# A change to a kernel

A Trainium2 kernel in raw Bass for eight cores. Each change is traced through the code before it is run; then its result is given, and at the end why.

## The inputs

From the reference program:

~~~python
D_MODEL = 1024
BATCH = 8
SEQ = 2048
DEPTH = 2
GRID_W = 64
CTX_LEN = 256
ROPE_THETA = 10000.0
EPS = 1e-6
Q_BLOCK = 128
MLA_HEADS = 8
MLA_Q_RANK = 256
MLA_KV_RANK = 128
MLA_NOPE = 64
MLA_ROPE = 32
MLA_V = 64
MLA_QK = MLA_NOPE + MLA_ROPE
NA_HEADS = 8
NA_HEAD_DIM = 64
NA_ROWS_MAX = 8
NA_COLS = 16
NA_DIM = NA_HEADS * NA_HEAD_DIM
GQA_HEADS = 8
GQA_KV_HEADS = 2
GQA_HEAD_DIM = 64
GQA_WINDOW = 128
DIFF_HEADS = 4
DIFF_HEAD_DIM = 64
FFN_HIDDEN = -(-8 * D_MODEL // (3 * 256)) * 256
EVEN_IN = [MLA_Q_RANK, MLA_KV_RANK, MLA_ROPE, NA_DIM, NA_DIM, NA_DIM]
EVEN_MIX = MLA_HEADS * MLA_V + NA_DIM
ODD_IN = [GQA_HEADS * GQA_HEAD_DIM, GQA_KV_HEADS * GQA_HEAD_DIM, GQA_KV_HEADS * GQA_HEAD_DIM,
          DIFF_HEADS * 2 * DIFF_HEAD_DIM, DIFF_HEADS * 2 * DIFF_HEAD_DIM, DIFF_HEADS * 2 * DIFF_HEAD_DIM]
ODD_MIX = GQA_HEADS * GQA_HEAD_DIM + DIFF_HEADS * 2 * DIFF_HEAD_DIM
def setup_inputs(seed: int = 0) -> dict:
    key = jax.random.key(seed)
    keys = list(jax.random.split(key, 48))
    def nrm(shape, s):
        return jax.random.normal(keys.pop(), shape, jnp.float32) * s
    def gain(n):
        return 1.0 + nrm((n,), 0.02)
    d = D_MODEL
    inp = {}
    inp['x'] = nrm((BATCH, SEQ, d), 1.0)
    inp['c'] = nrm((BATCH, d), 1.0)
    inp['ctx'] = nrm((BATCH, CTX_LEN, d), 1.0)
    inp['c_ctx'] = nrm((d,), 1.0)
    inp['l0_ada_w'] = nrm((d, 6 * d), 0.5 * d ** -0.5)
    inp['l0_ada_b'] = nrm((6 * d,), 0.02)
    inp['l0_norm1_g'] = gain(d)
    inp['l0_norm2_g'] = gain(d)
    inp['l0_w_in'] = nrm((d, sum(EVEN_IN)), d ** -0.5)
    inp['l0_mla_qa_g'] = gain(MLA_Q_RANK)
    inp['l0_mla_w_uq'] = nrm((MLA_Q_RANK, MLA_HEADS * MLA_QK), MLA_Q_RANK ** -0.5)
    inp['l0_mla_kva_g'] = gain(MLA_KV_RANK)
    inp['l0_mla_w_ukv'] = nrm((MLA_KV_RANK, MLA_HEADS * (MLA_NOPE + MLA_V)), MLA_KV_RANK ** -0.5)
    inp['l0_mla_qn_g'] = gain(MLA_QK)
    inp['l0_mla_kn_g'] = gain(MLA_QK)
    inp['l0_na_qn_g'] = gain(NA_HEAD_DIM)
    inp['l0_na_kn_g'] = gain(NA_HEAD_DIM)
    inp['l0_na_rpb'] = nrm((NA_HEADS, 2 * NA_ROWS_MAX - 1, 2 * NA_COLS - 1), 0.1)
    inp['l0_w_out'] = nrm((EVEN_MIX, d), EVEN_MIX ** -0.5)
    inp['l0_ffn_w_gate'] = nrm((d, FFN_HIDDEN), d ** -0.5)
    inp['l0_ffn_w_up'] = nrm((d, FFN_HIDDEN), d ** -0.5)
    inp['l0_ffn_w_down'] = nrm((FFN_HIDDEN, d), FFN_HIDDEN ** -0.5)
    inp['l1_ada_w'] = nrm((d, 6 * d), 0.5 * d ** -0.5)
    inp['l1_ada_b'] = nrm((6 * d,), 0.02)
    inp['l1_norm1_g'] = gain(d)
    inp['l1_norm2_g'] = gain(d)
    inp['l1_w_in'] = nrm((d, sum(ODD_IN)), d ** -0.5)
    inp['l1_gqa_qn_g'] = gain(GQA_HEAD_DIM)
    inp['l1_gqa_kn_g'] = gain(GQA_HEAD_DIM)
    inp['l1_gqa_sink'] = nrm((GQA_HEADS,), 0.5)
    inp['l1_diff_qn_g'] = gain(DIFF_HEAD_DIM)
    inp['l1_diff_kn_g'] = gain(DIFF_HEAD_DIM)
    inp['l1_diff_lq1'] = nrm((DIFF_HEAD_DIM,), 0.1)
    inp['l1_diff_lk1'] = nrm((DIFF_HEAD_DIM,), 0.1)
    inp['l1_diff_lq2'] = nrm((DIFF_HEAD_DIM,), 0.1)
    inp['l1_diff_lk2'] = nrm((DIFF_HEAD_DIM,), 0.1)
    inp['l1_diff_subln_g'] = gain(2 * DIFF_HEAD_DIM)
    inp['l1_w_out'] = nrm((ODD_MIX, d), ODD_MIX ** -0.5)
    inp['l1_ffn_w_gate'] = nrm((d, FFN_HIDDEN), d ** -0.5)
    inp['l1_ffn_w_up'] = nrm((d, FFN_HIDDEN), d ** -0.5)
    inp['l1_ffn_w_down'] = nrm((FFN_HIDDEN, d), FFN_HIDDEN ** -0.5)
    return inp
~~~

## The kernel

This version passes the check below. Parts that the changes do not touch are left out, as marked.

~~~python
import numpy as np
import concourse.bass as bass
import concourse.mybir as mybir
from concourse.bass_utils import run_bass_kernel_spmd
from concourse.alu_op_type import AluOpType as ALU
from contextlib import ExitStack
F32 = mybir.dt.float32
BF16 = mybir.dt.bfloat16
AF = mybir.ActivationFunctionType
AX = mybir.AxisListType
D = 1024
T = 2304
# ... lines 13 to 19 left out
CH = [(0, 512), (512, 512), (1024, 512), (1536, 512), (2048, 256)]
NOB = 18
PC, _n = {}, 0
for _k, _w in [('n10', 8), ('n20', 8), ('n11', 8), ('n21', 8), ('sub', 1), ('qa', 2), ('kva', 1), ('qnn', 1), ('qnr', 1), ('knn', 1), ('knr', 1),
               ('naq', 1), ('nak', 1), ('gq', 1), ('gk', 1), ('dq', 1), ('dk', 1), ('sink', 4), ('lam', 256), ('b0', 48), ('b1', 48), ('cv', 16)]:
# ... lines 25 to 32 stand in the diff
    def tab(h, rep):
        fr = (10000.0 ** (-np.arange(0, h, 2, dtype=np.float32) / np.float32(h))).astype(np.float32)
        ar = rows.astype(np.float32)[:, None] * fr[None, :]
# ... lines 36 to 39 left out
        return np.ascontiguousarray(np.stack([cos, sin], axis=1).astype(np.float32))
# ... lines 41 to 60 left out
def _view(a, off, dims):
    return bass.AP(a.tensor, a.offset + off, [list(a.ap[0])] + [list(x) for x in dims])
# ... lines 63 to 69 left out
    def up(self, key):
        assert key not in self.now, key
        self.n += self.step
        self.now[key] = self.n
        return self.step
    def __getitem__(self, key):
        return 1 if self.told is None else self.told[key]
def ring(items, n, base=0):
    return {it: (base + i % n, items[i - n] if i >= n else None) for i, it in enumerate(items)}
# ... lines 79 to 84 left out
def roped(st, it):
    return it[1] < 4 and (it[0] in ('kr', 'qr') or it[0] == 'hd' and st == 'P1')
def proj_items(st):
    o, out = ORD[st], []
# ... lines 89 to 103 stand in the diff
        if st == 'P0b':
            for j in range(4):
                out += [('hd', c, 'nq', j), ('hd', c, 'nk', j)] + v[j]
        else:
            w = [[('gv', c, t)] if t < ntile(c) else [] for t in range(4)]
            out += [('hd', c, 'gk', 0)]
# ... lines 110 to 135 stand in the diff
    out = [(m, 0, N, ()) for m in (16, 17)]
    if c == 4:
        return out
    if kind in ('mla', 'dif'):
# ... lines 140 to 167 left out
    for kind in kinds:
# ... lines 169 to 211 left out
def program(told):
    nc = bass.Bass("TRN2", target_bir_lowering=False)
    es = ExitStack()
    def din(name, shape):
        return nc.dram_tensor(name, list(shape), F32, kind="ExternalInput").ap()
    xin = din("xin", [8, 128, T])
    pcol_d = din("pcol", [128, NPC])
    mats_d = din("mats", [128, NMT])
# ... lines 220 to 225 left out
    ada_d = {l: din(f"ada{l}", [D, 6 * D]) for l in (0, 1)}
# ... lines 227 to 229 left out
    y_out = nc.dram_tensor("y", [8, 128, S], F32, kind="ExternalOutput").ap()
    X = {n: nc.dram_tensor(n, [8, 128, T], F32).ap() for n in ('x_mid0', 'x_l1', 'x_mid1')}
    X['xin'], X['y'] = xin, y_out
    HD = {n: nc.dram_tensor('h_' + n, [8, 128, T], BF16).ap() for n in ('n10', 'n20', 'n11', 'n21')}
# ... lines 234 to 240 stand in the diff
    lamt = sb("lamt", [128, 4])
    es_sink = sb("es_sink", [128, 4])
    subS = sb("subS", [128, 1])
# ... lines 244 to 246 left out
    pb = [ps[:, b * 512:(b + 1) * 512] for b in range(8)]
    pair = [ps[:, s * 1024:(s + 1) * 1024].rearrange("p (a n) -> p a n", a=2) for s in range(2)]
    def at(kb, free, dt=BF16):
        n = int(np.prod(free)) * (2 if dt == F32 else 1)
        o = int(kb * 512)
        assert o + n <= ARN, (kb, free)
        a = arena[:, o:o + n]
        if dt == F32:
            a = a.bitcast(F32)
        if len(free) == 2:
            a = a.rearrange("p (a b) -> p a b", a=free[0])
        elif len(free) == 3:
            a = a.rearrange("p (a b c) -> p a b c", a=free[0], b=free[1])
        return a
# ... lines 261 to 266 stand in the diff
    gq, gk, gv = at(13.5, (4, S)), at(45.5, (T,)), at(125, (18, 192))
    dq, dk, dv = at(29.5, (4, S)), at(99, (4, T)), at(171.5, (18, 512))
    mixA = at(99, (4, T))
    eb = at(125, (8 * 1472,))
# ... lines 271 to 277 stand in the diff
                    kro=[at(168 + 2 * i, (512,), F32) for i in range(2)], A=[at(172 + 2 * i, (512,), F32) for i in range(2)],
                    B=[at(176 + 2 * i, (512,), F32) for i in range(2)], R=[at(180 + 2 * i, (512,), F32) for i in range(4)],
                    cs=[at(188 + 4 * i, (2, 512), F32) for i in range(2)]),
        'P0b': dict(wi=at(153, (8, 1536)), h=[at(63 + 8 * i, (8, 512)) for i in range(2)], sq=[at(79 + i, (512,)) for i in range(6)],
                    R=[at(85 + 2 * i, (512,), F32) for i in range(4)], tab=[at(93, (1472,), F32), at(117, (1472,), F32)]),
        'P1': dict(wi=[at(149 + 4.5 * k, (2304,)) for k in range(5)] + [at(4.5 * k, (2304,)) for k in range(3)],
                   h=[at(56 + 8 * i, (8, 512)) for i in range(2)], sq=[at(50 + i, (512,)) for i in range(6)],
                   qb=[at(146 + i, (512,)) for i in range(2)], R=[at(72 + 2 * i, (512,), F32) for i in range(4)],
                   A=[at(132 + 2 * i, (512,), F32) for i in range(5)], B=[at(142 + 2 * i, (512,), F32) for i in range(2)],
                   cs=[(at(199, (512,), F32), at(201, (512,), F32)), (at(80, (512,), F32), at(190, (512,), F32))]),
# ... lines 288 to 294 stand in the diff
        'A0b': dict(PT=[at(a, (2, 512)) for a in (63, 65, 67, 69, 173, 175)], mixB=[at(71 + 4 * i, (4, 512)) for i in range(2)],
                    rc=[at(79 + 2 * i, (512,), F32) for i in range(2)], x=at(83, (8, 512), F32), h2=at(117, (8, 512)),
                    tmp=[at(193 + 2 * i, (512,), F32) for i in range(2)], R=at(197, (512,), F32), wo=at(177, (8, 1024))),
# ... lines 298 to 318 left out
    def sig(name, step=1):
        sigs[name] = Sig(nc, told, name, step)
        return sigs[name]
    CONST = sig('const', 16)
    MATS = sig('mats', 16)
# ... lines 324 to 330 stand in the diff
    FREE_D = [sig(f'free_d{b}') for b in range(8)]
    END = {n: sig('end_' + n) for n in ('pe', 'act', 'dve', 'pool', 'sp')}
    WGT = {n: sig('w_' + n, 16) for n in ('wi', 'wuq', 'wukv', 'wo', 'wg0', 'wg1', 'wg2', 'wg3', 'wu0', 'wu1', 'wu2', 'wu3', 'wd')}
    XT = sig('xt', 16)
    CS = [sig(f'cs{i}', 16) for i in range(2)]
    HL = [sig(f'hl{i}', 16) for i in range(2)]
    HST = [sig(f'hst{i}', 16) for i in range(2)]
# ... lines 338 to 340 left out
    VFILL = sig('vfill')
    XSQ = sig('xsq')
    SQ = sig('sq')
    QB = sig('qb')
    RS = sig('rs')
    NX = sig('nx')
# ... lines 347 to 352 stand in the diff
    RCD = sig('rcd')
    LND = sig('lnd')
    RCA = sig('rca')
# ... lines 356 to 371 left out
    def slot_of(st, c):
        return ORD[st].index(c) % 2
    def before(st, c, n=2):
        i = ORD[st].index(c)
        return ORD[st][i - n] if i >= n else None
# ... lines 377 to 384 stand in the diff
        return FREE_D[b].h, FREE_D[b][(st,) + it]
    def mix_of(st, g):
        if g[0] == 'dif':
            return MIX.h, MIX[(st,) + g]
        B = pv_bank(st, g)
# ... lines 390 to 400 left out
    def hd_out(it):
        t0, N = CH[it[1]]
# ... lines 403 to 405 left out
    def vout(st, it):
        m = CH[it[1]][0] // 128 + it[2]
        if it[0] == 'gv':
            return _view(gv, m * 192, [[128, 2], [1, 64]]), (2, 64)
        if st == 'P1':
            return dv[:, m, :], None
        v = vv if st == 'P0a' else nv
        return _view(v, m * 768, [[192, 4], [128, 2], [1, 64]]), (4, 2, 64)
    SLOT, PTS, PTP = {}, {}, {}
# ... lines 415 to 429 left out
    def prev_c(st, c, n=1):
# ... lines 431 to 435 left out
        if st in ('F0', 'F1'):
            return ('A0b', ORD['A0b'][-1]) if st == 'F0' else ('A1', ORD['A1'][-1])
        return None
    NX_OF = {'A0b': ('n20', 0, 2), 'A1': ('n21', 1, 2), 'F0': ('n11', 1, 1), 'P0a': ('n10', 0, 1)}
    def mods(st, c):
        _, l, n = NX_OF[st]
        s = 1 if c == 4 else 0
        o = 0 if n == 1 else 24
        return (lambda b: modA[l, n][:, b, s:s + 1]), (lambda b: mod[l][:, o + b, s:s + 1]), MODS[l, n]
    def pe(e):
        held = {}
        def fill(banks, key):
            seen = []
            for b in banks:
                if b in held and held[b] not in seen:
                    seen.append(held[b])
                    e.wait_ge(*freed(*held[b]))
# ... lines 453 to 459 stand in the diff
            q = (st,) + it
            b = PR[st]['q'][it][0]
            sl = slot_of(st, c)
            fill((b,), q)
            if kind in ('cq', 'ckv', 'kr'):
                col = {'cq': 128 * it[2], 'ckv': 256, 'kr': 384}[kind]
                e.wait_ge(WGT['wi'].h, WGT['wi'][st])
                e.wait_ge(H.h, H[st, c])
                for k in range(8):
                    ins = e.matmul(pb[b][:, 0:N], m['wi'][k][:, col:col + 128], m['h'][sl][:, k, 0:N], start=(k == 0), stop=(k == 7))
            elif kind in ('qr', 'qn'):
                col = 512 + it[2] * 128 if kind == 'qr' else it[2] * 128
                e.wait_ge(WGT['wuq'].h, WGT['wuq'][st])
                e.wait_ge(*fin_of(st, ('cq', c, 0)))
                e.wait_ge(*fin_of(st, ('cq', c, 1)))
# ... lines 475 to 496 left out
        def sums(st, it):
# ... lines 498 to 501 left out
            sl = slot_of(st, c)
            if it in PR[st]['ss']:
                b = PR[st]['ss'][it][0]
                sq = lambda i: m['sq'][PR[st]['sq'][i][0]][:, 0:N]
# ... lines 506 to 515 stand in the diff
                    ins = e.matmul(out, mt('one'), sq(it), start=False, stop=True)
                elif kind == 'ckv':
                    ins = e.matmul(out, mt('one'), sq(it), start=True, stop=True)
                elif kind == 'qn':
                    e.matmul(out, mt('blk'), sq(it), start=True, stop=False)
                    ins = e.matmul(out, mt('rs%d' % (it[2] % 2)), sq(('qr', c, it[2] // 2)), start=False, stop=True)
                elif kind == 'kn':
# ... lines 523 to 528 stand in the diff
            if roped(st, it):
                fill((7,), (q, 'rot'))
# ... lines 531 to 533 left out
        def ada(l, s, aw, b, key):
            fill((b,), key)
            e.wait_ge(CT.h, CT['c'])
            for j in range(4):
                for k in range(8):
                    ins = e.matmul(pb[b][:, 2 * j:2 * j + 2], aw[:, k, j * 128:(j + 1) * 128], cTb[:, 2 * k:2 * k + 2], start=(k == 0), stop=(k == 7))
            ins.then_inc(FULL[b].h, FULL[b].up(key))
        def scores(st, s):
# ... lines 542 to 545 left out
            sl = SLOT[key]
# ... lines 547 to 551 left out
            elif s[0] == 'op':
                c = s[1]
                t0, N = CH[c]
# ... lines 555 to 594 left out
        def values(st, s):
# ... lines 596 to 602 left out
            B = pv_bank(st, s[1:4])
# ... lines 604 to 624 left out
        def norm_sum(st, c, b, h):
            N = CH[c][1]
            fill((b,), (st, 'nss', c))
            e.wait_ge(XSQ.h, XSQ[st, c, 7 if st[0] == 'F' else 3])
# ... lines 629 to 631 left out
        for ph, st in enumerate(PHASES):
            begin(e, 'pe', ph)
# ... lines 634 to 642 stand in the diff
                        project(st, seq[i])
                    if i >= 2:
# ... lines 645 to 653 left out
            else:
                l = int(st[1])
                m = FM[l]
                for ci, c in enumerate(ORD[st]):
                    N = CH[c][1]
                    sl = slot_of(st, c)
# ... lines 660 to 673 left out
                    for d in range(8):
                        b = 4 + d % 4
                        fill((b,), (st, 'dn', c, d))
                        for f in range(NF):
                            if d == 0:
                                e.wait_ge(*hidden(st, c, f))
# ... lines 680 to 703 stand in the diff
            if kind in ('v', 'gv'):
                if (st, kind) != ('P1', 'v'):
                    e.wait_ge(VFILL.h, VFILL[st])
                out, shp = vout(st, it)
                src = pb[b]
                if shp == (2, 64):
                    src = src[:, 0:128].rearrange("p (j e) -> p j e", j=2)
                elif shp:
                    src = src.rearrange("p (a j e) -> p a j e", a=4, j=2)
                e.activation(out, src, AF.Copy).then_inc(FREE_A[b].h, FREE_A[b].up(q))
                return
# ... lines 715 to 721 stand in the diff
            else:
                i, pv = r['sq'][it]
                if pv:
                    pv = ss_of(pv)
                    b2 = r['ss'][pv][0]
                    e.wait_ge(FULL[b2].h, FULL[b2][(st,) + pv, 'ss'])
                e.activation(m['sq'][i][:, 0:N], pb[b][:, 0:N], AF.Square).then_inc(SQ.h, SQ.up(q))
            if roped(st, it):
                i, pv = r['qb'][it]
                if pv:
                    e.wait_ge(FULL[7].h, FULL[7][(st,) + pv, 'rot'])
                g = {'kr': 'knr', 'qr': 'qnr'}.get(kind) or HDOUT[it[2]][1]
                e.activation(m['qb'][i][:, 0:N], pb[b][:, 0:N], AF.Identity, scale=pc(g)).then_inc(QB.h, QB.up(q))
        def roots(st, it):
            r = PR[st]
            if it not in r['ss']:
                return
            kind, c = it[0], it[1]
# ... lines 740 to 751 stand in the diff
            e.activation(R, R, AF.Exp, scale=-0.5).then_inc(RS.h, RS.up(q))
        def step(st, s):
            key = (st,) + s
            m = AM[st]
            if s[0] == 'att':
                _, kind, c, g, i = s
                mk, lo, hi, _ = units(kind, c)[i]
                b = 2 * SLOT[key]
                pv = PTP[key]
                if pv:
                    e.wait_ge(PVD.h, PVD[pv])
# ... lines 763 to 765 left out
        def denominators(st, g):
# ... lines 767 to 770 left out
            B = pv_bank(st, g)
# ... lines 772 to 818 left out
        for ph, st in enumerate(PHASES):
# ... lines 820 to 889 left out
    def dve(e):
        stt = e.scalar_tensor_tensor
        def rope_cos(st, it):
# ... lines 893 to 895 left out
            t0, N = CH[c]
            m = PM[st]
            q = (st,) + it
            sl = slot_of(st, c)
            r = PR[st]
            b = r['q'][it][0]
            ro = roped(st, it)
            if kind == 'kr':
# ... lines 904 to 915 stand in the diff
                e.wait_ge(QB.h, QB[q])
                e.wait_ge(CS[sl].h, CS[sl][st, c])
# ... lines 918 to 921 left out
            ins.then_inc(FREE_D[b].h, FREE_D[b].up(q))
        def rope_sin(st, it):
# ... lines 924 to 929 left out
            i, pv = PR[st]['B'][it]
            if pv:
                e.wait_ge(PC_.h, PC_[(st,) + pv])
            e.wait_ge(FULL[7].h, FULL[7][q, 'rot'])
            e.tensor_tensor(m['B'][i][:, 0:N], pb[7][:, 0:N], m['cs'][slot_of(st, c)][1][:, 0:N], ALU.mult).then_inc(FREE_D[7].h, FREE_D[7].up((q, 'rot')))
# ... lines 935 to 955 stand in the diff
                if c2 is not None:
                    l2 = last_of(st, c2, ('qn',))
                    e.wait_ge(FULL[r['q'][l2][0]].h, FULL[r['q'][l2][0]][(st,) + l2])
                for j in range(2):
                    it2 = ('cq', c, j)
                    b = r['q'][it2][0]
                    stt(m['cqn'][sl][:, j, 0:N], pb[b][:, 0:N], pc('qa', j), R[:, 0:N], ALU.mult, ALU.mult).then_inc(FREE_D[b].h, FREE_D[b].up((st,) + it2))
                return
            if kind == 'ckv':
                if c2 is not None:
                    l2 = last_of(st, c2, ('kn', 'v'))
                    e.wait_ge(FULL[r['q'][l2][0]].h, FULL[r['q'][l2][0]][(st,) + l2])
# ... lines 968 to 973 left out
            elif roped(st, it):
                e.wait_ge(PC_.h, PC_[q])
                e.tensor_tensor(hd_out(it), m['A'][r['A'][it][0]][:, 0:N], R[:, 0:N], ALU.mult).then_inc(FIN.h, FIN.up(q))
                return
# ... lines 978 to 983 stand in the diff
                            _view(pcol[:, :], PC[f'b{l}'] + 4 * s, [[1, 4], [0, 2]]), ALU.add).then_inc(FREE_D[b].h, FREE_D[b].up(key))
            n = {3: 1, 9: 2}.get(s)
            if n:
                e.wait_ge(FREE_D[b].h, FREE_D[b][key])
                o = 8 if n == 1 else 32
                for t in range(2):
                    ins = stt(modA[l, n][:, :, t], mod[l][:, o:o + 8, t], 1.0, pc(f'n{n}{l}', 0, 8), ALU.add, ALU.mult)
                ins.then_inc(MODS.h, MODS.up((l, n)))
        def group(st, g):
            kind, c, h = g
            m = AM[st]
            t0, N = CH[c]
            tok = slice(t0, t0 + N)
            key = (st,) + g
            B = pv_bank(st, g)
# ... lines 999 to 1048 left out
        def mask(st, s):
# ... lines 1050 to 1053 left out
            for x in units(kind, c)[i][3]:
                if kind == 'na':
                    edge, p0, t0, n = x
# ... lines 1057 to 1063 left out
        def stream_norm(st, c, blocks, m):
            N = CH[c][1]
            A, _, ready = mods(st, c)
            e.wait_ge(RS.h, RS[st, 'res', c])
            pv = prior(st, c)
            for b in blocks:
                if b >= 2:
                    e.wait_ge(HB.h, HB[st, c, b - 2])
                elif pv:
                    e.wait_ge(HB.h, HB[pv + (6 + b,)])
                stt(m['tmp'][b % 2][:, 0:N], m['x'][:, b, 0:N], A(b), m['R'][:, 0:N], ALU.mult, ALU.mult).then_inc(NX.h, NX.up((st, c, b)))
        e.wait_ge(CONST.h, CONST['pcol'])
# ... lines 1076 to 1080 left out
        e.tensor_reduce(lamt[:, 0:2], lw[:, 0:128].rearrange("p (a b) -> p a b", a=2), AX.X, ALU.add).then_inc(LAMD.h, LAMD.up('dot'))
# ... lines 1082 to 1084 left out
        e.wait_ge(LAMD.h, LAMD['diff'])
        e.tensor_scalar(lamt[:, 0:1], lamt[:, 1:2], -LAM_INIT, None, ALU.add).then_inc(LAMD.h, LAMD.up('lam'))
        for ph, st in enumerate(PHASES):
# ... lines 1088 to 1101 stand in the diff
                        stream_norm('F0', ORD['F0'][-1], (2 * i - 14, 2 * i - 13), FM[0])
            elif st[0] == 'A':
                steps, late = AT[st]
# ... lines 1105 to 1107 left out
                for k in range(len(steps)):
# ... lines 1109 to 1114 left out
                    if s[0] == 'op':
                        _, c, j = s
# ... lines 1117 to 1149 left out
    def pool(e):
        mine = []
        def alone():
            if mine:
                e.wait_ge(*mine[-1])
        def done(s, key):
            mine.append((s.h, s[key]))
        def rope_sum(st, it):
# ... lines 1158 to 1165 left out
            e.wait_ge(FREE_D[b].h, FREE_D[b][q])
            e.wait_ge(FREE_D[7].h, FREE_D[7][q, 'rot'])
            alone()
            e.tensor_tensor(a[:, 0:N], a[:, 0:N], m['B'][PR[st]['B'][it][0]][:, 0:N], ALU.add).then_inc(PC_.h, PC_.up(q))
            done(PC_, q)
        def finish(st, it):
            kind, c = it[0], it[1]
            t0, N = CH[c]
            tok = slice(t0, t0 + N)
# ... lines 1175 to 1209 stand in the diff
            for b in blocks:
                e.wait_ge(NX.h, NX[st, c, b])
                e.tensor_scalar(h[:, b, 0:N], m['tmp'][b % 2][:, 0:N], Bc(b), None, ALU.add).then_inc(HB.h, HB.up((st, c, b)))
        def weights(dst, src, w, st, n):
            for k in range(n):
                e.dma_start(out=dst[k] if type(dst) is list else dst[:, k, :], in_=src[:, k, :]).then_inc(WGT[w].h, WGT[w].up(st if k == n - 1 else (st, k)))
        def ada(l, s, aw, i):
            src = ada_d[l].rearrange("(k p) n -> p k n", p=128)[:, :, s * 512:(s + 1) * 512]
            for k in range(8):
                e.dma_start(out=aw[:, k, :], in_=src[:, k, :]).then_inc(AW[i].h, AW[i].up((l, s) if k == 7 else (l, s, k)))
        def ffn_weights(l, names, wd):
            wgs = {'wg': wg_d, 'wu': wu_d}
            for w, gi in names:
                f0, n = FG[gi]
# ... lines 1224 to 1236 stand in the diff
            if st == 'P1':
                e.wait_ge(FULL[3].h, FULL[3]['F0', ORD['F0'][-1], NF - 1])
            if st[0] == 'P':
                ones = {'P0a': vv, 'P0b': nv, 'P1': gv}[st]
                e.memset(ones[:, :, 64:128] if st == 'P1' else ones[:, :, :, 64:128], 1.0).then_inc(VFILL.h, VFILL.up(st))
                seq = PR[st]['seq']
# ... lines 1243 to 1288 left out
    def sp(e):
        def chunk(src, c, b0=0, b1=8):
            t0, N = CH[c]
            return src.rearrange("k p t -> p k t")[:, b0:b1, t0:t0 + N]
        def load_x(st, c, x, src):
            e.dma_start(out=x[:, :, 0:CH[c][1]], in_=chunk(src, c)).then_inc(XT.h, XT.up((st, c)))
        def load_h(st, c, h, src):
            sl = slot_of(st, c)
            e.dma_start(out=h[sl][:, :, 0:CH[c][1]], in_=chunk(src, c)).then_inc(HL[sl].h, HL[sl].up((st, c)))
        def store_h(st, c, h, dst):
            sl = slot_of(st, c)
            e.dma_start(out=chunk(dst, c), in_=h[:, :, 0:CH[c][1]]).then_inc(HST[sl].h, HST[sl].up((st, c)))
        def load_cs(st, c):
            if c == 4:
                return
            t0, N = CH[c]
            sl = slot_of(st, c)
            c2 = before(st, c)
            if c2 is not None and c2 < 4:
                lr = [it for it in PR[st]['seq'] if it[1] == c2 and roped(st, it)][-1]
                e.wait_ge(FREE_D[7].h, FREE_D[7][(st,) + lr, 'rot'])
            for j in range(2):
                e.dma_start(out=PM[st]['cs'][sl][j][:, 0:N], in_=cs_d[st][:, j, t0:t0 + N]).then_inc(CS[sl].h, CS[sl].up((st, c) if j else (st, c, 0)))
        e.dma_start(out=pcol[:], in_=pcol_d).then_inc(CONST.h, CONST.up('pcol'))
        for ph, st in enumerate(PHASES):
            begin(e, 'sp', ph)
# ... lines 1315 to 1329 stand in the diff
                m = PM[st]
                tabs = [2, 2, 2, 2, 0] if st == 'P0b' else [0] * 5
                j = 0
                for k, c in enumerate(o):
                    c2 = before(st, c)
# ... lines 1335 to 1421 left out
def build():
    _, told = program({})
    nc, _ = program(told)
    return nc
_CACHE = {}
def _host_inputs(inputs):
# ... lines 1428 to 1431 left out
    pc = np.zeros((128, NPC), np.float32)
# ... lines 1433 to 1448 left out
    col('lam', np.repeat(np.concatenate([g('l1_diff_lq1'), g('l1_diff_lk1'), g('l1_diff_lq2'), g('l1_diff_lk2')])[None, :], 128, 0))
    col('b0', g('l0_ada_b').reshape(48, 128).T)
    col('b1', g('l1_ada_b').reshape(48, 128).T)
# ... lines 1452 to 1458 stand in the diff
    slots = [4 * q + s for q in range(2) for s in (0, 2, 1, 3)]
    uq = g('l0_mla_w_uq').reshape(256, 8, 96)
    wuq = np.concatenate([uq[:, :, 0:64].reshape(256, 512), uq[:, slots, 64:96].reshape(256, 256)], axis=1)
    ukv = g('l0_mla_w_ukv').reshape(128, 8, 128)
    wukv = np.concatenate([ukv[:, :, 0:64].reshape(128, 512), ukv[:, :, 64:128].reshape(128, 512)], axis=1)
# ... lines 1464 to 1487 left out
~~~

## The check

Each version is built for the chip and then run in the instruction-level simulator with its race detector on. The run must end, and the outputs must be finite and agree with the reference within bounds. A version can fail by a data race, a semaphore race, a deadlock, NaN or inf, wrong values, a read of memory that it has not written, or a refusal by the build. The simulator fills memory that was never written with NaN and refuses most reads of bytes that still belong to an earlier tile.

## Change 1, to the kernel above

~~~diff
--- before.py
+++ after.py
@@ -25,8 +25,9 @@
     PC[_k] = _n
     _n += _w
 NPC = _n
-MT = {k: i * 128 for i, k in enumerate(['one', 'blk', 'p64', 'p32', 'rs0', 'rs1', 'triA', 'triB'])}
+MT = {k: i * 128 for i, k in enumerate(['one', 'blk', 'p64', 'p32', 'rs0', 'rs1', 'triA', 'triB', 'b32', 'q0', 'q1'])}
 NMT = 128 * len(MT)
+NMK = 1024
 def _rope_tables():
     pos = np.arange(S)
     rows, cols = pos // GRID_W, pos % GRID_W
@@ -89,15 +90,25 @@
     if st == 'P0a':
         def front(c):
             return [('cq', c, 0), ('cq', c, 1), ('ckv', c, 0), ('kr', c, 0)]
-        out = [('nrm', o[0], 0)] + [('gap', 0, i) for i in range(4)] + front(o[0]) + [('nrm', o[1], 0)]
+        def sq(c):
+            return [('nsq', c, i) for i in range(4)]
+        def nb(c):
+            return [('nb', c, b) for b in range(8)]
+        def mixed(items, others):
+            r = []
+            for i, it in enumerate(items):
+                r += [it] + others[i:i + 1]
+            return r + others[len(items):]
+        out = sq(o[0]) + [('nrm', o[0], 0)] + [('gap', 0, i) for i in range(2)] + nb(o[0]) + [('gap', 0, i) for i in range(2, 5)]
+        out += front(o[0]) + sq(o[1]) + [('nrm', o[1], 0)]
         for k, c in enumerate(o):
             v = [[('v', c, t)] if t < ntile(c) else [] for t in range(4)]
-            out += [('qr', c, 0), ('qn', c, 0), ('qn', c, 1)] + v[0] + [('qr', c, 1), ('qn', c, 2), ('qn', c, 3)]
+            a = [('qr', c, 0), ('qn', c, 0), ('qn', c, 1), ('qp', c, 0)] + v[0] + [('qr', c, 1), ('qn', c, 2), ('qn', c, 3), ('qp', c, 1)] + v[1]
+            out += mixed(a, nb(o[k + 1]) if k + 1 < len(o) else [])
+            out += [('kn', c, 0), ('kn', c, 1), ('kp', c, 0)] + v[2]
             if k + 1 < len(o):
                 out += front(o[k + 1])
-            out += v[1] + [('kn', c, 0), ('kn', c, 1)] + v[2] + [('kn', c, 2), ('kn', c, 3)] + v[3]
-            if k + 2 < len(o):
-                out.append(('nrm', o[k + 2], 0))
+            out += mixed([('kn', c, 2), ('kn', c, 3), ('kp', c, 1)] + v[3], sq(o[k + 2]) + [('nrm', o[k + 2], 0)] if k + 2 < len(o) else [])
         return out
     for c in o:
         v = [[('v', c, t)] if t < ntile(c) else [] for t in range(4)]
@@ -110,26 +121,29 @@
             for j in range(4):
                 out += ([('hd', c, 'gq', j)] if c < 4 else []) + v[j] + ([('hd', c, 'dq', j)] if c < 4 else []) + w[j] + [('hd', c, 'dk', j)]
     return out
+NORM = ('nsq', 'nrm', 'nb', 'gap', 'qp', 'kp')
 def proj_rings(st):
     seq = proj_items(st)
     sel = lambda f: [it for it in seq if f(it)]
     ro = lambda it: roped(st, it)
-    r = dict(seq=seq, q=ring(sel(lambda it: it[0] not in ('nrm', 'gap')), 5))
-    ss = sel(lambda it: it[0] in ('nrm', 'ckv', 'qn', 'kn', 'hd') or it[0] == 'cq' and it[2] == 1)
+    r = dict(seq=seq, q=ring(sel(lambda it: it[0] not in NORM), 5))
+    ss = sel(lambda it: it[0] in ('nrm', 'ckv', 'qn', 'kn', 'qp', 'kp', 'hd') or it[0] == 'cq' and it[2] == 1)
     r['ss'] = ring(ss, 2, 5)
-    r['R'] = ring(ss, 4)
+    r['R'] = ring([it for it in ss if it[0] != 'nrm'], 4)
     r['sq'] = ring(sel(lambda it: it[0] in ('cq', 'ckv', 'qr', 'qn', 'kn', 'hd')), 6)
     r['qb'] = ring(sel(ro), 2)
     r['B'] = ring(sel(ro), 2)
+    r['pk'] = ring(sel(lambda it: it[0] in ('qp', 'kp')), 4)
     r['A'] = ring(sel(lambda it: it[0] == 'qr'), 2) if st == 'P0a' else ring(sel(ro), 5)
-    r['nrm'] = ring(sel(lambda it: it[0] == 'nrm'), 1)
     return r
 PR = {st: proj_rings(st) for st in ('P0a', 'P0b', 'P1')}
 def ss_of(it):
     if it[0] == 'cq':
         return ('cq', it[1], 1)
     if it[0] == 'qr':
-        return ('qn', it[1], 2 * it[2] + 1)
+        return ('qp',) + it[1:]
+    if it[0] in ('qn', 'kn'):
+        return ('qp' if it[0] == 'qn' else 'kp', it[1], it[2] // 2)
     return it
 def units(kind, c):
     N = CH[c][1]
@@ -234,7 +248,7 @@
     def sb(name, shape, dt=F32):
         return es.enter_context(nc.sbuf_tensor(name, list(shape), dt))
     pcol = sb("pcol_s", [128, NPC])
-    mats = sb("mats_s", [128, NMT], BF16)
+    mats = sb("mats_s", [128, NMK], BF16)
     cTb = sb("cTb", [128, 16], BF16)
     mod = {l: sb(f"mod{l}", [128, 48, 2]) for l in (0, 1)}
     modA = {(l, n): sb(f"modA{l}{n}", [128, 8, 2]) for l in (0, 1) for n in (1, 2)}
@@ -261,6 +275,8 @@
     def pc(name, i=0, w=1):
         return pcol[:, PC[name] + i:PC[name] + i + w]
     def mt(name, rows=slice(0, 128)):
+        if MT[name] >= NMK:
+            return PM['P0a']['mq'][rows, MT[name] - NMK:MT[name] - NMK + 128]
         return mats[rows, MT[name]:MT[name] + 128]
     q0, k0, vv = at(0, (8, S + 256)), at(36, (8, T)), at(72, (18, 4, 192))
     nk, nq, nv = at(0, (4, T)), at(18, (4, T)), at(36, (18, 4, 192))
@@ -271,7 +287,7 @@
     ebI = eb[:, 0:8 * 576].rearrange("p (h n) -> p h n", h=8)
     ebE = eb[:, 8 * 576:].rearrange("p (h n) -> p h n", h=8)
     PM = {
-        'P0a': dict(wi=at(99, (8, 512)), wuq=at(107, (2, 768)), wukv=at(110, (1024,)), x=at(112, (8, 512), F32), xsq=at(128, (8, 512)),
+        'P0a': dict(wi=at(99, (8, 512)), wuq=at(107, (2, 768)), wukv=at(110, (1024,)), x=at(112, (8, 512), F32), Rn=at(196, (512,), F32), pk=[at(128 + i, (512,)) for i in range(4)], mq=at(132, (384,)),
                     h=[at(136 + 8 * i, (8, 512)) for i in range(2)], sq=[at(152 + i, (512,)) for i in range(6)],
                     qb=[at(158 + i, (512,)) for i in range(2)], sqkr=[at(160 + i, (512,)) for i in range(2)],
                     cqn=[at(162 + 2 * i, (2, 512)) for i in range(2)], ckvn=[at(166 + i, (512,)) for i in range(2)],
@@ -288,7 +304,7 @@
     }
     PM['P0a']['cs'] = [(a[:, 0, :], a[:, 1, :]) for a in PM['P0a']['cs']]
     PM['P0a']['wi'], PM['P0b']['wi'] = ([PM[n]['wi'][:, k, :] for k in range(8)] for n in ('P0a', 'P0b'))
-    aw0 = [at(36 + 8 * i, (8, 512)) for i in range(4)]
+    aw0 = at(36, (8, 2048))
     AM = {
         'A0a': dict(PT=[at(a, (2, 512)) for a in (117, 119, 121, 123, 193, 195)], rc=[at(125 + 2 * i, (512,), F32) for i in range(2)],
                     aw=[at(129 + 8 * i, (8, 512)) for i in range(3)]),
@@ -324,7 +340,8 @@
     CT = sig('ct')
     LAMD = sig('lamd')
     LAMA = sig('lama')
-    AW = [sig(f'aw{i}', 16) for i in range(4)]
+    AW = [sig(f'aw{i}', 16) for i in range(3)]
+    AWK = [sig(f'awk{k}', 16) for k in range(8)]
     MODS = sig('mods')
     FULL = [sig(f'full{b}') for b in range(8)]
     FREE_A = [sig(f'free_a{b}') for b in range(8)]
@@ -347,6 +364,7 @@
     FIN = sig('fin')
     PC_ = sig('pcsum')
     PF = sig('pf')
+    PK = [sig(f'pk{i}', 16) for i in range(4)]
     H = sig('h')
     PVD = sig('pvd')
     MSK = sig('msk')
@@ -377,8 +395,8 @@
     def last_of(st, c, kinds):
         return [it for it in PR[st]['seq'] if it[0] in kinds and it[1] == c][-1]
     def fin_of(st, it):
-        if it[0] == 'nrm':
-            return NX.h, NX[(st,) + it, 7]
+        if it[0] in ('qp', 'kp'):
+            return PF.h, PF[(st,) + it]
         if it[0] == 'hd' and roped(st, it):
             return FIN.h, FIN[(st,) + it]
         b = PR[st]['q'][it][0]
@@ -453,7 +471,7 @@
                 held[b] = (banks[0], key)
         def project(st, it):
             kind, c = it[0], it[1]
-            if kind in ('nrm', 'gap'):
+            if kind in NORM:
                 return
             t0, N = CH[c]
             m = PM[st]
@@ -506,10 +524,10 @@
                 out = pb[b][:, 0:N]
                 fill((b,), (q, 'ss'))
                 if kind == 'nrm':
-                    e.wait_ge(XSQ.h, XSQ[q])
+                    e.wait_ge(XSQ.h, XSQ[st, c, 3])
                     for k in range(8):
-                        ins = e.matmul(out, mt('one'), m['xsq'][:, k, 0:N], start=(k == 0), stop=(k == 7))
-                else:
+                        ins = e.matmul(out, mt('one'), m['h'][sl][:, k, 0:N], start=(k == 0), stop=(k == 7))
+                elif kind not in ('qp', 'kp'):
                     e.wait_ge(SQ.h, SQ[q])
                 if kind == 'cq':
                     e.matmul(out, mt('one'), sq(('cq', c, 0)), start=True, stop=False)
@@ -523,6 +541,14 @@
                     e.wait_ge(SQ.h, SQ[st, 'kr', c, 0])
                     e.matmul(out, mt('blk'), sq(it), start=True, stop=False)
                     ins = e.matmul(out, mt('one', slice(0, 32)), m['sqkr'][sl][0:32, 0:N], start=False, stop=True)
+                elif kind in ('qp', 'kp'):
+                    n = kind[0] + 'n'
+                    e.matmul(out, mt('q0'), sq((n, c, 2 * it[2])), start=True, stop=False)
+                    e.matmul(out, mt('q1'), sq((n, c, 2 * it[2] + 1)), start=False, stop=False)
+                    if kind == 'qp':
+                        ins = e.matmul(out, mt('b32'), sq(('qr', c, it[2])), start=False, stop=True)
+                    else:
+                        ins = e.matmul(out, mt('one', slice(0, 32)), m['sqkr'][sl][0:32, 0:N], start=False, stop=True)
                 elif kind == 'hd':
                     ins = e.matmul(out, mt('blk'), sq(it), start=True, stop=True)
                 ins.then_inc(FULL[b].h, FULL[b].up((q, 'ss')))
@@ -634,9 +660,14 @@
             if st[0] == 'P':
                 if st == 'P0a':
                     e.wait_ge(MATS.h, MATS['mats'])
-                    for s in range(4):
-                        e.wait_ge(AW[s].h, AW[s][0, s])
-                        ada(0, s, aw0[s], s, (st, 'ada', s))
+                    e.wait_ge(CT.h, CT['c'])
+                    fill((0,), (st, 'ada'))
+                    for k in range(8):
+                        e.wait_ge(AWK[k].h, AWK[k]['w'])
+                        for j in range(16):
+                            ins = e.matmul(pb[0][:, 2 * j:2 * j + 2], aw0[:, k, j * 128:(j + 1) * 128], cTb[:, 2 * k:2 * k + 2],
+                                           start=(k == 0 and j == 0), stop=(k == 7 and j == 15))
+                    ins.then_inc(FULL[0].h, FULL[0].up((st, 'ada')))
                 seq = PR[st]['seq']
                 for i in range(len(seq) + 2):
                     if i < len(seq):
@@ -680,24 +711,28 @@
                             ins = e.matmul(pb[b][:, 0:N], m['wd'][f][:, d * 128:(d + 1) * 128], m['act'][f][:, 0:N], start=(f == 0), stop=(f == NF - 1))
                         ins.then_inc(FULL[b].h, FULL[b].up((st, 'dn', c, d)))
             end(e, 'pe', ph)
-    SSN = {'nrm': D, 'cq': 256, 'ckv': 128, 'qn': 96, 'kn': 96, 'hd': 64}
+    SSN = {'nrm': D, 'cq': 256, 'ckv': 128, 'qn': 96, 'kn': 96, 'qp': 96, 'kp': 96, 'hd': 64}
     def act(e):
         def squares(st, it):
             kind, c = it[0], it[1]
-            if kind == 'gap':
+            if kind in ('nrm', 'nb', 'gap', 'qp', 'kp') or kind == 'v' and st == 'P0a':
                 return
             t0, N = CH[c]
             m = PM[st]
             q = (st,) + it
             sl = slot_of(st, c)
             r = PR[st]
-            if kind == 'nrm':
-                pv = r['nrm'][it][1]
-                if pv:
-                    b = r['ss'][pv][0]
-                    e.wait_ge(FULL[b].h, FULL[b][(st,) + pv, 'ss'])
-                e.wait_ge(XT.h, XT[st, c])
-                e.activation(m['xsq'][:, :, 0:N], m['x'][:, :, 0:N], AF.Square).then_inc(XSQ.h, XSQ.up(q))
+            if kind == 'nsq':
+                c2 = before(st, c)
+                for j in range(it[2] + 1):
+                    e.wait_ge(XT.h, XT[st, c, j])
+                if it[2] == 0:
+                    if c2 is not None:
+                        kr = ('kr', c2, 0)
+                        e.wait_ge(FULL[r['q'][kr][0]].h, FULL[r['q'][kr][0]][(st,) + kr])
+                        e.wait_ge(HST[sl].h, HST[sl][st, c2])
+                bs = slice(2 * it[2], 2 * it[2] + 2)
+                e.activation(m['h'][sl][:, bs, 0:N], m['x'][:, bs, 0:N], AF.Square).then_inc(XSQ.h, XSQ.up(q[:1] + q[2:]))
                 return
             b = r['q'][it][0]
             e.wait_ge(FULL[b].h, FULL[b][q])
@@ -715,7 +750,7 @@
             if kind == 'kr':
                 c2 = before(st, c)
                 if c2 is not None:
-                    l2 = last_of(st, c2, ('kn',))
+                    l2 = last_of(st, c2, ('kp',))
                     b2 = r['ss'][l2][0]
                     e.wait_ge(FULL[b2].h, FULL[b2][(st,) + l2, 'ss'])
                 e.activation(m['sqkr'][sl][0:32, 0:N], pb[b][0:32, 0:N], AF.Square).then_inc(SQ.h, SQ.up(q))
@@ -740,12 +775,17 @@
             N = CH[c][1]
             q = (st,) + it
             b = r['ss'][it][0]
-            i, pv = r['R'][it]
-            R = PM[st]['R'][i][:, 0:N]
+            if kind == 'nrm':
+                R = PM[st]['Rn'][:, 0:N]
+                pv = before(st, c, 1)
+                if pv is not None:
+                    e.wait_ge(NX.h, NX[st, 'nb', pv, 7])
+                pv = None
+            else:
+                i, pv = r['R'][it]
+                R = PM[st]['R'][i][:, 0:N]
             if pv:
                 e.wait_ge(*fin_of(st, pv))
-                if pv[0] in ('qn', 'kn'):
-                    e.wait_ge(PF.h, PF[(st,) + pv])
             e.wait_ge(FULL[b].h, FULL[b][q, 'ss'])
             e.activation(R, pb[b][:, 0:N], AF.Ln, bias=EPS, scale=1.0 / SSN[kind]).then_inc(FREE_A[b].h, FREE_A[b].up((q, 'ss')))
             e.wait_ge(FREE_A[b].h, FREE_A[b][q, 'ss'])
@@ -904,12 +944,12 @@
                 out, g = m['kro'][sl], 'knr'
                 c2 = before(st, c)
                 if c2 is not None:
-                    e.wait_ge(PF.h, PF[(st,) + last_of(st, c2, ('kn',))])
+                    e.wait_ge(PF.h, PF[(st,) + last_of(st, c2, ('kp',))])
             else:
                 i, pv = r['A'][it]
                 out, g = m['A'][i], 'qnr' if kind == 'qr' else HDOUT[it[2]][1]
                 if pv and kind == 'qr':
-                    e.wait_ge(PF.h, PF[st, 'qn', pv[1], 2 * pv[2] + 1])
+                    e.wait_ge(PF.h, PF[(st, 'qp') + pv[1:]])
                 elif pv:
                     e.wait_ge(*fin_of(st, pv))
             if ro:
@@ -935,21 +975,21 @@
         def finish(st, it):
             kind, c = it[0], it[1]
             r = PR[st]
-            if it not in r['ss']:
-                return
             t0, N = CH[c]
-            tok = slice(t0, t0 + N)
             m = PM[st]
             q = (st,) + it
+            if kind == 'nb':
+                A, _, ready = mods(st, c)
+                b = it[2]
+                e.wait_ge(RS.h, RS[st, 'nrm', c, 0])
+                e.wait_ge(MODS.h, ready)
+                stt(m['x'][:, b, 0:N], m['x'][:, b, 0:N], A(b), m['Rn'][:, 0:N], ALU.mult, ALU.mult).then_inc(NX.h, NX.up(q))
+            if it not in r['ss'] or kind in ('nrm', 'qp', 'kp'):
+                return
+            tok = slice(t0, t0 + N)
             sl = slot_of(st, c)
             R = m['R'][r['R'][it][0]]
             e.wait_ge(RS.h, RS[q])
-            if kind == 'nrm':
-                A, _, ready = mods(st, c)
-                e.wait_ge(MODS.h, ready)
-                for b in range(8):
-                    stt(m['x'][:, b, 0:N], m['x'][:, b, 0:N], A(b), R[:, 0:N], ALU.mult, ALU.mult).then_inc(NX.h, NX.up((q, b)))
-                return
             b = r['q'][it][0]
             c2 = before(st, c)
             if kind == 'cq':
@@ -978,6 +1018,15 @@
             else:
                 ins = stt(hd_out(it), pb[b][:, 0:N], pc(HDOUT[it[2]][1]), R[:, 0:N], ALU.mult, ALU.mult)
             ins.then_inc(FREE_D[b].h, FREE_D[b].up(q))
+        def evacuate_v(st, it):
+            if it[0] != 'v' or st != 'P0a':
+                return
+            q = (st,) + it
+            b = PR[st]['q'][it][0]
+            out, _ = vout(st, it)
+            e.wait_ge(VFILL.h, VFILL[st])
+            e.wait_ge(FULL[b].h, FULL[b][q])
+            e.tensor_copy(out, pb[b].rearrange("p (a j e) -> p a j e", a=4, j=2)).then_inc(FREE_D[b].h, FREE_D[b].up(q))
         def modulation(l, s, b, key):
             e.wait_ge(FULL[b].h, FULL[b][key])
             e.tensor_tensor(mod[l][:, 4 * s:4 * s + 4, :], pb[b][:, 0:8].rearrange("p (j t) -> p j t", j=4),
@@ -1088,14 +1137,21 @@
             begin(e, 'dve', ph)
             if st[0] == 'P':
                 if st == 'P0a':
-                    for s in range(4):
-                        modulation(0, s, s, (st, 'ada', s))
+                    e.wait_ge(FULL[0].h, FULL[0][st, 'ada'])
+                    e.tensor_tensor(mod[0][:, 0:16, :], pb[0][:, 0:32].rearrange("p (j t) -> p j t", j=16),
+                                    _view(pcol[:, :], PC['b0'], [[1, 16], [0, 2]]), ALU.add).then_inc(FREE_D[0].h, FREE_D[0].up((st, 'ada')))
+                    e.wait_ge(FREE_D[0].h, FREE_D[0][st, 'ada'])
+                    for t in range(2):
+                        ins = stt(modA[0, 1][:, :, t], mod[0][:, 8:16, t], 1.0, pc('n10', 0, 8), ALU.add, ALU.mult)
+                    ins.then_inc(MODS.h, MODS.up((0, 1)))
                 seq = PR[st]['seq']
                 for i in range(len(seq) + 3):
                     if i < len(seq):
                         rope_cos(st, seq[i])
                     if 2 <= i < len(seq) + 2:
                         rope_sin(st, seq[i - 2])
+                    if 1 <= i <= len(seq):
+                        evacuate_v(st, seq[i - 1])
                     if i >= 3:
                         finish(st, seq[i - 3])
                     if st == 'P1' and 7 <= i < 11:
@@ -1175,35 +1231,30 @@
             m = PM[st]
             q = (st,) + it
             sl = slot_of(st, c)
-            if kind == 'nrm':
+            if kind == 'nb':
                 _, Bc, ready = mods(st, c)
+                b = it[2]
                 e.wait_ge(MODS.h, ready)
-                c2 = before(st, c)
-                if c2 is not None:
-                    kr = ('kr', c2, 0)
-                    e.wait_ge(FULL[PR[st]['q'][kr][0]].h, FULL[PR[st]['q'][kr][0]][(st,) + kr])
-                    e.wait_ge(HST[sl].h, HST[sl][st, c2])
+                e.wait_ge(NX.h, NX[q])
                 alone()
-                for b in range(8):
-                    e.wait_ge(NX.h, NX[q, b])
-                    ins = e.tensor_scalar(m['h'][sl][:, b, 0:N], m['x'][:, b, 0:N], Bc(b), None, ALU.add)
-                ins.then_inc(H.h, H.up((st, c)))
-                done(H, (st, c))
-            elif kind in ('qn', 'kn'):
+                key = (st, c) if b == 7 else (st, c, b)
+                e.tensor_scalar(m['h'][sl][:, b, 0:N], m['x'][:, b, 0:N], Bc(b), None, ALU.add).then_inc(H.h, H.up(key))
+                done(H, key)
+            elif kind in ('qp', 'kp'):
                 R = m['R'][PR[st]['R'][it][0]]
+                i, pv = PR[st]['pk'][it]
+                if pv:
+                    e.wait_ge(PK[i].h, PK[i][(st,) + pv])
                 e.wait_ge(RS.h, RS[q])
-                src = ('qr', c, it[2] // 2) if kind == 'qn' else ('kr', c, 0)
+                src = ('qr', c, it[2]) if kind == 'qp' else ('kr', c, 0)
                 if roped(st, src):
                     e.wait_ge(PC_.h, PC_[(st,) + src])
                 else:
                     e.wait_ge(*freed(PR[st]['q'][src][0], (st,) + src))
-                rp = m['A'][PR[st]['A'][src][0]] if kind == 'qn' else m['kro'][sl]
-                for j in range(2):
-                    r = slice(64 * j + 32 * (it[2] % 2), 64 * j + 32 * (it[2] % 2) + 32)
-                    alone()
-                    key = q if j else (q, 0)
-                    e.tensor_tensor((q0 if kind == 'qn' else k0)[64:96, 2 * it[2] + j, tok], rp[r, 0:N], R[r, 0:N], ALU.mult).then_inc(PF.h, PF.up(key))
-                    done(PF, key)
+                rp = m['A'][PR[st]['A'][src][0]] if kind == 'qp' else m['kro'][sl]
+                alone()
+                e.tensor_tensor(m['pk'][i][:, 0:N], rp[:, 0:N], R[:, 0:N], ALU.mult).then_inc(PF.h, PF.up(q))
+                done(PF, q)
         def stream_shift(st, c, blocks, m, h):
             N = CH[c][1]
             _, Bc, ready = mods(st, c)
@@ -1224,13 +1275,14 @@
                 weights(FM[l][w][gi], wgs[w][l].rearrange("(k p) n -> p k n", p=128)[:, :, f0 * 128:(f0 + n) * 128], f'{w}{gi}', f'F{l}', 8)
             if wd:
                 weights(FM[l]['wd'], wd_d[l].rearrange("(f p) n -> p f n", p=128), 'wd', f'F{l}', NF)
-        e.dma_start(out=mats[:], in_=mats_d).then_inc(MATS.h, MATS.up('mats'))
+        e.dma_start(out=mats[:], in_=mats_d[:, 0:NMK]).then_inc(MATS.h, MATS.up('kept'))
+        e.dma_start(out=PM['P0a']['mq'], in_=mats_d[:, NMK:NMT]).then_inc(MATS.h, MATS.up('mats'))
         for ph, st in enumerate(PHASES):
             begin(e, 'pool', ph)
             win = {l: win_d[l].rearrange("(k p) n -> p k n", p=128) for l in (0, 1)}
             if st == 'P0a':
-                for s in range(4):
-                    ada(0, s, aw0[s], s)
+                for k in range(8):
+                    e.dma_start(out=aw0[:, k, :], in_=ada_d[0][k * 128:(k + 1) * 128, 0:2048]).then_inc(AWK[k].h, AWK[k].up('w'))
                 weights(PM[st]['wi'], win[0][:, :, 0:512], 'wi', st, 8)
                 weights(PM[st]['wuq'], wuq_d.rearrange("(k p) n -> p k n", p=128), 'wuq', st, 2)
                 e.dma_start(out=PM[st]['wukv'], in_=wukv_d).then_inc(WGT['wukv'].h, WGT['wukv'].up(st))
@@ -1315,15 +1367,50 @@
             o = ORD[st]
             if st == 'P0a':
                 m = PM[st]
+                def place(it):
+                    kind, c, j = it
+                    t0, N = CH[c]
+                    i = PR[st]['pk'][it][0]
+                    e.wait_ge(PF.h, PF[(st,) + it])
+                    for n, h in enumerate((0, 2, 1, 3)):
+                        e.dma_start(out=(q0 if kind == 'qp' else k0)[64:96, 4 * j + h, t0:t0 + N], in_=m['pk'][i][32 * n:32 * n + 32, 0:N]
+                                    ).then_inc(PK[i].h, PK[i].up((st,) + it if n == 3 else (st,) + it + (n,)))
+                def load_part(k, j):
+                    t0, N = CH[o[k]]
+                    if k:
+                        e.wait_ge(H.h, H[(st, o[k - 1]) if j == 3 else (st, o[k - 1], 2 * j + 1)])
+                    e.dma_start(out=m['x'][:, 2 * j:2 * j + 2, 0:N], in_=chunk(xin, o[k], 2 * j, 2 * j + 2)).then_inc(XT.h, XT.up((st, o[k], j)))
+                def keep(k):
+                    e.wait_ge(H.h, H[st, o[k]])
+                    store_h(st, o[k], m['h'][slot_of(st, o[k])], HD['n10'])
+                for j in range(4):
+                    load_part(0, j)
+                load_cs(st, o[0])
+                load_cs(st, o[1])
+                for j in range(4):
+                    load_part(1, j)
+                keep(0)
                 for k, c in enumerate(o):
-                    if k:
-                        e.wait_ge(H.h, H[st, o[k - 1]])
-                    load_x(st, c, m['x'], xin)
-                    if k:
-                        store_h(st, o[k - 1], m['h'][slot_of(st, o[k - 1])], HD['n10'])
-                    load_cs(st, c)
-                e.wait_ge(H.h, H[st, o[-1]])
-                store_h(st, o[-1], m['h'][slot_of(st, o[-1])], HD['n10'])
+                    more = k + 2 < len(o)
+                    if more:
+                        load_part(k + 2, 0)
+                    place(('qp', c, 0))
+                    if more:
+                        load_part(k + 2, 1)
+                        load_part(k + 2, 2)
+                    place(('qp', c, 1))
+                    if more:
+                        load_part(k + 2, 3)
+                    if k + 1 < len(o):
+                        keep(k + 1)
+                    place(('kp', c, 0))
+                    if more:
+                        load_cs(st, o[k + 2])
+                    place(('kp', c, 1))
+                for it in PR[st]['pk']:
+                    if it[1] == o[-1]:
+                        i = PR[st]['pk'][it][0]
+                        e.wait_ge(PK[i].h, PK[i][(st,) + it])
                 for c in o[-2:]:
                     e.wait_ge(HST[slot_of(st, c)].h, HST[slot_of(st, c)][st, c])
             elif st[0] == 'P':
@@ -1452,7 +1539,8 @@
     kk = np.arange(128)[:, None]
     mm = np.arange(128)[None, :]
     mats = np.concatenate([np.ones((128, 128)), kk // 64 == mm // 64, kk == (mm ^ 16), kk == (mm ^ 8),
-                           kk // 32 == 2 * (mm // 64), kk // 32 == 2 * (mm // 64) + 1, mm <= kk, kk <= mm], axis=1).astype(np.float32)
+                           kk // 32 == 2 * (mm // 64), kk // 32 == 2 * (mm // 64) + 1, mm <= kk, kk <= mm, kk // 32 == mm // 32,
+                           (kk // 64 == mm // 64) & (mm // 32 % 2 == 0), (kk // 64 == mm // 64) & (mm // 32 % 2 == 1)], axis=1).astype(np.float32)
     w0, w1 = g('l0_w_in'), g('l1_w_in')
     kr = w0[:, 384:416]
     win0 = np.concatenate([w0[:, 0:384], kr, kr, kr, kr, w0[:, 416:]], axis=1)
~~~

### Trace

1. The diff in order.
- `MT` gains `b32`, `q0`, `q1`. `NMK = 1024` splits the resident `mats` from `mq`.
- `proj_items('P0a')` adds `nsq`, `nb`, `qp`, `kp`. `proj_rings` drops `nrm` from the `R` ring and adds a `pk` ring of 4. `ss_of` is retargeted.
- The P0a map drops `xsq` (128..136) and adds `pk` 128..132, `mq` at 132 and `Rn` at 196. `aw0` becomes one buffer at 36.
- `AW` shrinks to 3. `AWK` (8) and `PK` (4) are new.
- PE: the `nrm` sum reads `h`, `qp`/`kp` sums are added, and the ada matmuls go to bank 0 alone.
- ACT: `nsq` squares into `h` two blocks at a time, waiting on `XT[st, c, j]`. `nrm` roots go to `Rn`.
- DVE: `nb` scales per block, `evacuate_v` is added, and there is one modulation.
- Pool: `nb` shift, `qp`/`kp` products into `pk`, two mats DMAs, eight ada DMAs.
- SP: `load_part`, `place`, `keep`.
- Host: three more matrices.

2. Space. `aw0` is 8*2048*2 = 32 KiB, 36..68, the same range as before. `mq` is 768 bytes at 132, below `h` at 136. `pk` ends at 132. `Rn` takes 196..198, and `cs` ends at 188+8 = 196. No P0a buffer printed overlaps another, so this closes.

3. Matrices. `mt('b32')` has offset 1024, so `mq[:, 0:128]`; `q1` ends at 384. `MATS` receives 16 under 'kept' and 16 under 'mats'. PE waits only for `MATS['mats']` = 32, the full total, so both transfers have landed however they interleave. Closed.

4. Ada matmuls. All sixteen j groups write `pb[0][:, 0:32]` with `start=(k == 0 and j == 0)`. The Trainium skill's PSUM page says that a first matmul clears the written-bits of the whole bank for its quadrants, and that later ones overwrite clear columns and add on set ones. At k=0, j=1..15 overwrite; at k=1..7 all add. This is right. Each k has its own `AWK[k]`, so an early row's wait cannot be met by another row's DMA. DVE reads 32 columns after FULL[0].

5. Head order. Matrix `q0` sends heads 0 and 1 of the first qn block to output rows 0-31 and 64-95; `q1` sends the second block's heads 2 and 3 to rows 32-63 and 96-127. The 32-row groups hold heads 0, 2, 1, 3, as `slots` has them, and `place` enumerates `(0, 2, 1, 3)`. The values agree.

6. Reuse of `h` for squares. `nsq` part 0 of chunk o[2] waits for FULL of `kr` of o[0] and `HST[sl][st, c2]`. PE sums read `h` before FULL of `nrm`. ACT roots follow, then DVE `nb` waits RS, and Pool waits `NX[q]` before overwriting `h`. The chain is complete. `Rn` is rewritten only after `NX[st, 'nb', pv, 7]`. Closed.

7. Refill of `x`. `load_part(k, j)` waits for H of block 2j+1 of the earlier chunk, and Pool's shift of that block is the last reader of blocks 2j and 2j+1. For j=3 it waits `H[st, o[k-1]]`, block 7. No write lands on live data.

8. SP order as a deadlock source. At k=0: part 0 of o[2] needs H(o[1], 1), `place(('qp', c, 0))` needs PF, parts 1 and 2 need blocks 3 and 5, and `keep` needs block 7. In `mixed` the nb items of o[1] are interleaved with qr, qn, qp in that order, so blocks 0..3 come by the time of qp 0. Pool's `pk` wait is on the same slot one chunk back, since each chunk has four such items. No cycle appears in the printed lines.

9. `place` semaphores. Four DMAs go to `PK[i]`, and only n=3's total (64 per use) is waited for. The next use of slot i needs PF, and Pool takes that only after waiting for `PK[i]`, so uses never overlap. This closes cleanly.

10. `XT`. It is one semaphore, `XT = sig('xt', 16)`. SP starts with `for j in range(4): load_part(0, j)`; with k=0 there is no wait, so four DMAs are in flight together, each with `.then_inc(XT.h, ...)`. Their told totals are 16, 32, 48, 64. ACT's `nsq` does `for j in range(it[2] + 1): e.wait_ge(XT.h, XT[st, c, j])`. For `nsq` 0 that is a wait for 16 on a semaphore that four unordered DMAs are raising. Can increments other than part 0's meet it?

11. The Trainium skill's DMA page says that each participating engine posts its own +1 and that completion is not FIFO per issuing engine. It also says that with two DMAs in flight on one semaphore, a wait for the first's total can pass on the second's early increments. Part 1 writes blocks 2:4. If part 1's engines finish first, the count can reach 16 while blocks 0:2 are partly unwritten, and ACT then reads `x[:, 0:2]`. The loop over j does not help: its waits name smaller totals on the same counter. Only the wait for 64 (part 3) is sound for this first chunk, and it comes after parts 0..2 have been read.

12. Does anything serialise the parts elsewhere? For o[1], `load_part(1, j)` waits for H of o[0]'s block 2j+1, which says nothing about part j-1 of o[1] having landed. The second chunk therefore has the same exposure. The first chunk has no wait at all between its four issues, so the ambiguity is present at the first `nsq`.

13. Contrast. `WGT`, `CS` and `PK` put several DMAs on one semaphore but, in the printed waits, wait only for the final total. The removed code had one `load_x` per chunk, with the next behind H. `XT` in P0a is the one printed partial wait over DMAs in flight together.

14. Remaining places. `evacuate_v` waits VFILL and FULL and raises FREE_D; the body of `freed`, which must now find v under FREE_D, is left out. `last_of` with ('kn', 'v') still finds items for the two-tile chunk. sq ring reuse waits for the `qp`/`kp` sum, which PE issues before the sixth later item.

15. Weighing. Arithmetic, space and buffer reuse close. The fault met first is the partial wait on `XT` at the first `nsq`: four DMAs raise one counter with nothing ordering them, so different increments can meet the wait. It also exposes a data race on `x`, but the wait itself is the ambiguous object. The doubt is whether the detector treats DMAs of one queue as ordered. The forecast is a semaphore race.

Verdict before the run: it fails with a semaphore race (chance of passing: 17 in 100).

### Result

The version failed with a semaphore race.

~~~text
SemaphoreRace: Activation (I-16677) waits for semaphore $159 xt >= 16, which can be met by SP (I-26629) (incremented it to 16) and also by SP (I-26632) (incremented it to 64): on hardware the wait may pass after either.
~~~

## Trying a fix

Steps 10 and 11 found this: Activation's `xt >= 16` is the first `nsq` wait, and SP I-26629 and I-26632, raising to 16 and 64, are parts 0 and 3 of one chunk. Each part needs its own counter; one final wait would discard the split loading.

~~~diff
--- before.py
+++ after.py
@@ -350,4 +350,5 @@
     WGT = {n: sig('w_' + n, 16) for n in ('wi', 'wuq', 'wukv', 'wo', 'wg0', 'wg1', 'wg2', 'wg3', 'wu0', 'wu1', 'wu2', 'wu3', 'wd')}
     XT = sig('xt', 16)
+    XP = [sig(f'xp{j}', 16) for j in range(4)]
     CS = [sig(f'cs{i}', 16) for i in range(2)]
     HL = [sig(f'hl{i}', 16) for i in range(2)]
@@ -726,5 +727,5 @@
                 c2 = before(st, c)
                 for j in range(it[2] + 1):
-                    e.wait_ge(XT.h, XT[st, c, j])
+                    e.wait_ge(XP[j].h, XP[j][st, c, j])
                 if it[2] == 0:
                     if c2 is not None:
@@ -1380,5 +1381,5 @@
                     if k:
                         e.wait_ge(H.h, H[(st, o[k - 1]) if j == 3 else (st, o[k - 1], 2 * j + 1)])
-                    e.dma_start(out=m['x'][:, 2 * j:2 * j + 2, 0:N], in_=chunk(xin, o[k], 2 * j, 2 * j + 2)).then_inc(XT.h, XT.up((st, o[k], j)))
+                    e.dma_start(out=m['x'][:, 2 * j:2 * j + 2, 0:N], in_=chunk(xin, o[k], 2 * j, 2 * j + 2)).then_inc(XP[j].h, XP[j].up((st, o[k], j)))
                 def keep(k):
                     e.wait_ge(H.h, H[st, o[k]])
~~~

Each part counter has one DMA in flight: the next chunk's part j is issued only after `H` of block 2j+1, which follows all four `nsq` waits through `XSQ`, `RS` and `NX`. Four more semaphores are needed, and `xt` is $159, so the 256 on the core, of which some are reserved, likely suffice. The main risk is a fault in the new Pool, `place` or bank order that the first stop hid; the printed chains show none. Chance of passing: 72 in 100.

The patched version passed the check.

The run confirms that four counters, one per part, remove the reported race and that no further fault shows in the simulator; the patched version was not run on a chip. The patch cures the fault and keeps the split loads and the two-block squares. It costs four semaphores. The waits that `nsq` repeats for earlier parts are already met and add no order. No printed line shows another place to mend.

## Why change 1 failed

The rule comes from the message and from the Trainium skill's DMA page: a wait on a semaphore shared by DMAs in flight together is sound only at the total of all of them, because early engine completions of one can fill another's count. Before the change, one `load_x` raised `XT` per chunk, and the next was issued behind `H` of the chunk before it.

On a chip the result could be wrong: the page reports stale data read on trn2 with a shared semaphore, cured by one semaphore per in-flight buffer. This kernel on a chip is not run.

The trace in hindsight. The forecast was right, by the right cause. Steps 10 and 11 decided it.

Step 8 is false in "blocks 0..3 come by the time of qp 0". `mixed` yields qr, nb 0, qn, nb 1, qn, nb 2, qp, nb 3, so only blocks 0..2 precede qp 0 and block 3 follows directly. Its conclusion is unaffected.

Step 2 is also too broad in "No P0a buffer printed overlaps another": `aw0` at 36..68 lies inside `k0 = at(36, (8, T))`, which P0a fills. The space still closes, because `k0` is written only after projections that wait for H, and H follows MODS and so the ada matmuls.

Step 15's doubt about "DMAs of one queue as ordered" is settled for this wait: the message does not treat the increments of these two SP DMAs so. The race on `x` it names was not reported by the failing run, and the patched version, whose waits are per part, closes it. The exposure of the second chunk in step 12 is not reported by the message; the same patch covers it.

To carry over. When several DMAs raise one semaphore, check every wait that names an intermediate total. It is sound only if each increment it does not count is ordered after the wait, or after the increments that it counts. DMAs issued together have neither order: wait for their full total, or give each its own semaphore.
